# A change to a kernel

A Trainium2 kernel in raw Bass. Each change is traced through the code before it is run; then its result is given, and at the end why.

## The inputs

From the reference program:

~~~python
D_MODEL = 1024
BATCH = 1
SEQ = 1024
DEPTH = 1
DEC_BATCH = 8
DEC_SEQ = 8
PAST_LEN = 8192
PAGE_SIZE = 128
D_MIX = D_MODEL
D_S5 = D_MIX // 2
D_LRU = D_MIX - D_S5
S5_GROUP = 16
S5_GROUPS = D_S5 // S5_GROUP
S5_STATE = 64
LRU_HEADS = 8
LRU_HEAD_DIM = D_LRU // LRU_HEADS
CONV_W = 4
LRU_C = 8.0
N_MEM = 256
XA_HEADS = 4
XA_HEAD_DIM = D_MODEL // XA_HEADS
N_EXPERT_GROUPS = 4
EXPERTS_PER_GROUP = 8
N_EXPERTS = N_EXPERT_GROUPS * EXPERTS_PER_GROUP
TOP_K_IN_GROUP = 2
D_FF_EXPERT = D_MODEL // 4
EPS = 1e-6
kernel_name = "hymba_s5_rglru_hiermoe_step"
~~~

The reference program's inputs, by name, type and shape:

~~~text
x_prompt: float32 [1, 1024, 1024]
x_sample: float32 [8, 8, 1024]
mem_prompt: float32 [1, 256, 1024]
cache_mem_k: float32 [1, 8, 256, 4, 256]
cache_mem_v: float32 [1, 8, 256, 4, 256]
state_s5_re: float32 [1, 8, 32, 64]
state_s5_im: float32 [1, 8, 32, 64]
state_lru_h: float32 [1, 8, 512]
state_lru_conv: float32 [1, 8, 3, 512]
g_mix: float32 [1, 1024]
w_in: float32 [1, 1024, 1536]
s5_lam_re: float32 [1, 32, 64]
s5_lam_im: float32 [1, 32, 64]
s5_log_dt: float32 [1, 32]
s5_b_re: float32 [1, 32, 64, 16]
s5_b_im: float32 [1, 32, 64, 16]
s5_c_re: float32 [1, 32, 16, 64]
s5_c_im: float32 [1, 32, 16, 64]
s5_d: float32 [1, 32, 16]
s5_w_glu: float32 [1, 512, 512]
s5_b_glu: float32 [1, 512]
lru_conv_w: float32 [1, 4, 512]
lru_conv_b: float32 [1, 512]
lru_w_a: float32 [1, 8, 64, 64]
lru_b_a: float32 [1, 8, 64]
lru_w_x: float32 [1, 8, 64, 64]
lru_b_x: float32 [1, 8, 64]
lru_lam: float32 [1, 512]
w_out: float32 [1, 1024, 1024]
g_xa: float32 [1, 1024]
g_mem: float32 [1, 1024]
xa_w_q: float32 [1, 1024, 1024]
xa_w_k: float32 [1, 1024, 1024]
xa_w_v: float32 [1, 1024, 1024]
xa_w_o: float32 [1, 1024, 1024]
g_moe: float32 [1, 1024]
moe_w_group: float32 [1, 1024, 4]
moe_w_expert: float32 [1, 1024, 32]
moe_w_gate: float32 [1, 32, 1024, 256]
moe_w_up: float32 [1, 32, 1024, 256]
moe_w_down: float32 [1, 32, 256, 1024]
g_final: float32 [1024]
~~~

## The kernel

This version passes the check below. Parts that the changes do not touch are left out, as marked.

~~~python
import math
from contextlib import ExitStack
import concourse.bass as bass
from concourse import mybir
D = 1024
P = 128
KD = D // P
SEQ = 1024
NB, DS = 8, 8
TOK = SEQ + NB * DS
NT = (TOK + P - 1) // P
ROWS = [min(P, TOK - i * P) for i in range(NT)]
CHUNKS = [(0, 512), (512, 512), (1024, TOK - 1024)]
DH = 512
CT = DH // P
GRP, GC, GN = 32, 16, 64
GP = GRP // 2
L = 8
CK = SEQ // L
CS = CK + NB
# ... lines 21 to 29 left out
VECS = [("g_mix", 8), ("g_mem", 8), ("g_xa", 8), ("g_moe", 8), ("s5_b_glu", 4), ("s5_d", 4),
        ("lru_conv_w", 16), ("lru_conv_b", 4), ("lru_b_a", 4), ("lru_b_x", 4), ("lru_lam", 4),
        ("state_lru_h", 32)]
COL, _at = {}, 0
for _n, _k in VECS:
    COL[_n] = _at
# ... lines 36 to 39 left out
tp_full tp_free ta_full ta_free ma_full ma_free md_full md_free
act_own dve_own pool_own ident_ok std_ok xn_ok
dt_ok ang_ok trig_ok scal_ok bbar_ok gnat_ok g_read h_ok klag_ok wab_zero t_zero small_ok
par_ok spx_ok xc_ok gates_ok te_ok sqrt_arg sq_ok ylru_ok xc_read s_ok end_ok hs_ok ydc_ok yg_ok
kv_grp in_grp t_read gates_mm s_mm lru_ends kv_out small_out chunk_out ut_in kv_in ys5_ok
# ... lines 45 to 49 left out
def hybrid_layer(nc, I, O, W):
    f32, i32, u32 = mybir.dt.float32, mybir.dt.int32, mybir.dt.uint32
    ALU, ACT, AX = mybir.AluOpType, mybir.ActivationFunctionType, mybir.AxisListType
    MUL, ADD, SUB = ALU.mult, ALU.add, ALU.subtract
    ctx = ExitStack()
    with ctx:
        def sb(name, shape, dt=f32):
            return ctx.enter_context(nc.sbuf_tensor(name, shape, dt))
        sem = {n: ctx.enter_context(nc.semaphore(n)) for n in SEMS.split()}
        bank = [ctx.enter_context(nc.psum_tensor(f"bank{b}", [P, 512], f32)) for b in range(8)]
        ident = sb("ident", [P, P])
        par = sb("par", [P, 232])
        convst = par[:, 136:232].rearrange("p (s k c) -> p s k c", s=NB, k=3)
        rstd = sb("rstd", [P, 12])
        ssq = sb("ssq", [P, 12])
        m4sp, m8sp, spt = sb("m4sp", [P, 4]), sb("m8sp", [P, 4]), sb("spt", [P, 24])
        zero1 = sb("zero1", [P, 2])
        sp7 = sb("sp7", [P, 7, GP])
        pw = sb("pw", [P, 2, L + 1, GP])
        h0t = sb("h0t", [P, 2, NB, GP])
        fin = sb("fin", [P, 2, NB, GP])
        finp = sb("finp", [P, 2, GP])
        lh = sb("lh", [P, 1 + NB, CT])
        lc = sb("lc", [P, 1 + NB, 3, CT])
        rank_a = sb("arena", [P, 50960])
# ... lines 75 to 83 left out
        R_KT, R_V, R_HT, R_UT, R_GL, R_XL = 0, 2048, 4096, 12800, 17152, 21504
        R_H, R_G, R_WR, R_TMP = 25964, 30572, 34668, 42860
        kt, vv = reg(R_KT, KD, NM), reg(R_V, MT, D)
        ht = reg(R_HT, KD, TOK)
        ut, gl = reg(R_UT, CT, TOK), reg(R_GL, CT, TOK)
        XLW = 3 + SEQ + NB * (3 + DS)
        xl = reg(R_XL, CT, XLW)
        hmat = reg(R_H, 2, GP, L + 1, GC)
        gmat = reg(R_G, GP, 2, P)
        tmat = reg(R_G, GRP, P)
# ... lines 94 to 109 left out
        uch = reg(R_WR + 4096, GRP, CS)
        xc = reg(R_TMP + 300, CT, TOK)
        lru_w = [[reg(a + 1088 * s, TOK) for s in range(3)] for a in (R_TMP + 300 + 4352, R_KT)]
        cost, sint = reg(R_KT, GP, CK), reg(R_V, GP, CK)
        st = reg(R_XL, 2, GP, CS)
        wglu = reg(R_WR, CT, DH)
        rot1, rot2 = reg(R_UT + 1024, GH, CK), reg(R_UT + 2048, GH, CK)
        yd = reg(R_XL, CT, TOK)
        sig = [reg(R_WR + 2560 + 408 * s, 408) for s in range(2)]
        wab = reg(R_UT, 2, CT, P)
# ... lines 120 to 133 left out
        ptmp2 = sb('ptmp2', [P, 96])
        st_flat = reg(R_XL, 2 * GP * CS)
# ... lines 136 to 139 left out
        G_TP0 = tile_fills(10) + 4
        MA_Q = 8 + 36 + 24 + 16 + 12 + 24
        MA_PV = MA_Q
        MA_R = MA_PV + 16 + NB + NT
        TP_XA = G_TP0 + 8 + 2
        TP_P = TP_XA + 2 * NT
        TP_M = TP_P + 16 + 5 * NB
# ... lines 147 to 158 left out
        PV_DONE = [MA_PV + 3 * b + 5 for b in range(7)] + [MA_PV + 16 + NB]
# ... lines 160 to 199 left out
        def _(sp):
            for name, rows in VECS:
                sp.dma_start(parin[COL[name]:COL[name] + rows, :], I[name]).then_inc(sem["par_in"], 16)
            sp.dma_start(cstin[0:NB * 3 * CT, :], I["state_lru_conv"]).then_inc(sem["par_in"], 16)
            def load_x(n):
                if n >= 3:
                    sp.wait_ge(sem["tp_full"], tile_fills(n - 3))
# ... lines 207 to 227 left out
            sp.wait_ge(sem["ma_free"], 8)
            sp.dma_start(O["mem_k"].rearrange("(m p) d -> p m d", p=P), kst[:, :, :]).then_inc(sem["kv_out"], 16)
            sp.dma_start(O["mem_v"].rearrange("(m p) d -> p m d", p=P), vv[:, :, :]).then_inc(sem["kv_out"], 16)
            sp.wait_ge(sem["tp_free"], tile_fills(4) + 4)
            sp.dma_start(W["kt"], kt[:, :, :].rearrange("p k m -> p (k m)")).then_inc(sem["kv_out"], 16)
            sp.wait_ge(sem["ma_full"], 20)
            sp.dma_start(win[0][:, :, :], I["w_in"][:, 1024:1536].rearrange("(k p) n -> p k n", p=P)).then_inc(sem["win_in0"], 16)
            sp.wait_ge(sem["ma_free"], 8 + 24)
# ... lines 236 to 246 left out
            for s in range(L):
                sp.dma_start(tmat[16 * (L - 1 - s):16 * (L - s), :, 16 * s:P],
                             W["klag"].rearrange("c (g n) -> c g n", g=GRP)[:, :, 0:P - 16 * s]).then_inc(sem["t_in"], 16)
            sp.wait_ge(sem["ma_full"], 60)
            sp.dma_start(wglu[:, :, :], I["w_glu"].rearrange("(k p) n -> p k n", p=P)).then_inc(sem["glu_in"], 16)
            sp.wait_ge(sem["ta_free"], Y_TA0 + GRP)
# ... lines 253 to 259 left out
            sp.wait_ge(sem["small_ok"], 2)
# ... lines 261 to 265 left out
            sp.wait_ge(sem["small_ok"], 3)
# ... lines 267 to 269 left out
            sp.wait_ge(sem["ylru_ok"], CT)
            sp.dma_start(kt[:, :, :].rearrange("p k m -> p (k m)"), W["kt"]).then_inc(sem["kv_in"], 16)
            sp.dma_start(vv[:, :, :], O["mem_v"].rearrange("(m p) d -> p m d", p=P)).then_inc(sem["kv_in"], 16)
            sp.wait_ge(sem["ta_full"], Y_TA0 + GRP)
            sp.dma_start(wout[:, :, :], I["w_out"].rearrange("(k p) n -> p k n", p=P)).then_inc(sem["wout_in"], 16)
            sp.wait_ge(sem["ys5_ok"], 3 * CT)
            for g in range(2):
                sp.dma_start(xres[:, 4 * g:4 * g + 4, :], I["x"][512 * g:512 * g + 512, :].rearrange("(i p) d -> p i d", p=P)).then_inc(sem[f"x_res{g}"], 16)
            sp.dma_start(xres[0:ROWS[8], 8, :], I["x"][SEQ:TOK, :]).then_inc(sem["x_res2"], 16)
# ... lines 279 to 283 left out
            for b in range(NB):
# ... lines 285 to 304 left out
            sp.wait_ge(sem["ma_full"], MA_PV + 16 + NB)
            sp.wait_ge(sem["ma_free"], MA_PV + 16 + NB)
# ... lines 307 to 325 left out
            sp.dma_start(gfin[:, :], I["g_final"].to_broadcast([P, D])).then_inc(sem["gf_in"], 16)
# ... lines 327 to 341 left out
            sp.wait_ge(sem["kv_out"], 48)
        @block.gpsimd
        def _(pool):
# ... lines 345 to 351 left out
            nc.gpsimd.memset(par[:, 104:136], 0.0).then_inc(sem["ident_ok"], 1)
# ... lines 353 to 356 left out
            pool.dma_start(W["klag"].rearrange("c (g n) -> c g n", g=GRP), klag[0:16, :, :, :].rearrange("c a b n -> c (a b) n")).then_inc(sem["klag_out"], 16)
# ... lines 358 to 372 left out
            pool.wait_ge(sem["ma_full"], MA_PV + 16 + NB)
# ... lines 374 to 416 left out
        def _(pe):
# ... lines 418 to 427 left out
            nc.tensor.transpose(b[:, 136:232], cstin[0:96, :], ident[0:96, 0:96]).then_inc(sem["tp_full"], 1)
# ... lines 429 to 436 left out
                    last.then_inc(sem["tp_full"], 1)
            def memory(q):
                pe.wait_ge(sem[f"wkv_in{q % 3}"], 16 * (q // 3 + 1))
                for m in range(MT):
                    b = claim(MA, ma, "ma_free")
# ... lines 442 to 446 left out
            pe.wait_ge(sem["tp_free"], 5)
            memory(0)
            memory(1)
            for m in range(MT):
                pe.wait_ge(sem["ma_free"], 4)
                for hf in range(2):
                    b = claim(TP, tp, "tp_free")
                    for k in range(4):
                        c = (hf * 4 + k) * P
                        last = nc.tensor.transpose(b[:, k * P:k * P + P], kst[:, m, c:c + P], ident[:, :])
                    last.then_inc(sem["tp_full"], 1)
            for n in range(5, 8):
                norm_t(n)
            memory(2)
            memory(3)
            for n in range(8, NT + MT):
                norm_t(n)
            def project(g, slot, fills, chunks=range(3)):
                pe.wait_ge(sem[f"win_in{slot}"], fills * 16)
                for ci in chunks:
                    c0, w = CHUNKS[ci]
                    if g == 0:
                        pe.wait_ge(sem["tp_free"], HT_READY[ci])
                    for m in range(CT):
                        b = claim(MA, ma, "ma_free")
                        for k in range(KD):
                            last = nc.tensor.matmul(b[:, 0:w], win[slot][:, k, m * P:m * P + P], ht[:, k, c0:c0 + w], start=k == 0, stop=k == KD - 1)
                        last.then_inc(sem["ma_full"], 1)
            project(0, 0, 1)
            pe.wait_ge(sem["scal_ok"], 1)
            b = claim(TP, tp, "tp_free")
            for j in range(7):
                last = nc.tensor.transpose(b[:, j * GP:j * GP + GP], q16[0:GP, 11 + j, :], ident[0:GP, 0:GP])
            last.then_inc(sem["tp_full"], 1)
            pe.wait_ge(sem["bnat_in"], 16 * 18)
            for ri in range(2):
                b = claim(TP, tp, "tp_free")
                for j in range(4):
                    last = nc.tensor.transpose(b[:, j * P:j * P + P], craw[:, ri, j, :], ident[:, :])
                last.then_inc(sem["tp_full"], 1)
            pe.wait_ge(sem["state_in"], 32)
            b = claim(TP, tp, "tp_free")
# ... lines 489 to 495 stand in the diff
                    b = claim(TP, tp, "tp_free")
                    for j in range(4):
# ... lines 498 to 503 stand in the diff
                    b = claim(TA, ta, "ta_free")
                    for j in range(4):
                        gp = q * 4 + j
                        for ri in range(2):
                            last = nc.tensor.matmul(b[0:GC, j * P:j * P + P], bbar[64 * l:64 * l + 64, ri, gp, :],
                                                    hmat[64 * l:64 * l + 64, ri, gp, 0:L, :].rearrange("p t c -> p (t c)"), start=ri == 0, stop=ri == 1)
                    last.then_inc(sem["ta_full"], 1)
            project(2, 0, 2, [0])
            pe.wait_ge(sem["u_in"], 16 * L)
            for gp in range(GP):
                b = claim(MA, ma, "ma_free")
                for ri in range(2):
                    for l in range(2):
                        last = nc.tensor.matmul(b[64 * l:64 * l + 64, ri * CS:ri * CS + CS], gmat[:, gp, ri, 64 * l:64 * l + 64],
                                                uch[:, 2 * gp + l, :], start=True, stop=True)
                last.then_inc(sem["ma_full"], 1)
            project(2, 0, 2, [1, 2])
            def gates(c):
                if c == 0:
                    pe.wait_ge(sem["gate_w_in"], 64)
                    pe.wait_ge(sem["xc_ok"], CT)
                for a in range(2):
                    for c0, w in CHUNKS:
                        b = claim(MA, ma, "ma_free")
                        nc.tensor.matmul(b[:, 0:w], wab[:, a, c, :], xc[:, c, c0:c0 + w], start=True, stop=True).then_inc(sem["ma_full"], 1)
            gates(0)
# ... lines 530 to 537 stand in the diff
                    nc.tensor.matmul(b[:, o:o + CS], tmat[:, g, :], uch[:, g, :], start=True, stop=False)
                    for ri in range(2):
# ... lines 540 to 546 stand in the diff
            nc.tensor.transpose(b[0:36, 0:P], lh[:, :, :].rearrange("p s c -> p (s c)"), ident[:, :])
            nc.tensor.transpose(b[0:108, P:2 * P], lc[:, :, :, :].rearrange("p s k c -> p (s k c)"), ident[:, :]).then_inc(sem["tp_full"], 1)
            pe.wait_ge(sem["end_ok"], 1)
            b = claim(TP, tp, "tp_free")
            for ri in range(2):
                nc.tensor.transpose(b[:, ri * P:ri * P + P], fin[:, ri, :, :].rearrange("p s g -> p (s g)"), ident[:, :])
            for ri in range(2):
                last = nc.tensor.transpose(b[0:GP, (2 + ri) * P:(3 + ri) * P], finp[:, ri, :], ident[:, :])
            last.then_inc(sem["tp_full"], 1)
            pe.wait_ge(sem["glu_in"], 16)
            for c in range(CT):
                pe.wait_ge(sem["yg_ok"], c + 1)
            for t0, t1 in TSPLIT:
                for m in range(CT):
                    b = claim(MA, ma, "ma_free")
                    for k in range(CT):
                        last = nc.tensor.matmul(b[:, 0:(t1 - t0) * CS], wglu[:, k, m * P:m * P + P], yd[:, k, t0 * CS:t1 * CS], start=k == 0, stop=k == CT - 1)
                    last.then_inc(sem["ma_full"], 1)
            def resid(i, lhs, w):
                if i == 0:
                    pe.wait_ge(sem[w[1]], w[2])
                for nh in range(2):
                    b = claim(MD, md, "md_free")
                    for k in range(KD):
                        last = nc.tensor.matmul(b[0:ROWS[i], :], lhs(k, i), w[0][:, k, nh * 512:nh * 512 + 512], start=k == 0, stop=k == KD - 1)
                    last.then_inc(sem["md_full"], 1)
            def norm2_t(i, done):
                pe.wait_ge(sem["xn2_ok"], done + i + 1)
                r = ROWS[i]
                for hf in range(2):
                    b = claim(TP, tp, "tp_free")
                    for k in range(4):
                        c = (hf * 4 + k) * P
                        last = nc.tensor.transpose(b[:, k * P:k * P + r], xns[i % 2][0:r, c:c + P], ident[0:r, 0:r])
                    last.then_inc(sem["tp_full"], 1)
            def query(ci):
                c0, w = CHUNKS[ci]
                for m in range(KD):
                    b = claim(MA, ma, "ma_free")
# ... lines 586 to 588 left out
            pe.wait_ge(sem["ys5_ok"], 3 * CT)
            pe.wait_ge(sem["ylru_ok"], CT)
            for i in range(NT):
                resid(i, lambda k, i: (ut if k < CT else gl)[:, k % CT, i * P:i * P + ROWS[i]], (wout, "wout_in", 16))
# ... lines 593 to 595 left out
            pe.wait_ge(sem["tp_free"], TP_XA + 8)
            query(0)
            norm2_t(8, 0)
            pe.wait_ge(sem["tp_free"], TP_XA + 16)
            query(1)
            pe.wait_ge(sem["tp_free"], TP_XA + 18)
            query(2)
            def scores(s):
                c, h = s // XH, s % XH
                if s == 0:
                    pe.wait_ge(sem["ma_free"], MA_Q)
# ... lines 607 to 623 left out
                        last.then_inc(sem["tp_full"], 1)
                return tp.n + 1
            def sample_scores(s, ktb_n):
                pe.wait_ge(sem["tp_free"], ktb_n)
                b = claim(TA, ta, "ta_free")
                q0 = SEQ + 32 * (s // 4)
# ... lines 630 to 638 left out
                last.then_inc(sem["tp_full"], 1)
                return tp.n + 1
            def sample_pv(s, pts_n):
                pe.wait_ge(sem["tp_free"], pts_n)
                b = claim(MA, ma, "ma_free")
                for k in range(KD):
                    c0 = 32 * (k // 2) + DS * (s % 4)
                    for m in range(MT):
                        last = nc.tensor.matmul(b[:, k * DS:k * DS + DS], cache[CSLOT[s]][:, 1, m, k * P:k * P + P], pts[:, m, c0:c0 + DS], start=m == 0, stop=m == MT - 1)
                last.then_inc(sem["ma_full"], 1)
            scores(0)
            for s in range(8):
# ... lines 651 to 656 left out
                    last.then_inc(sem["tp_full"], 1)
# ... lines 658 to 663 left out
                pe.wait_ge(sem["tp_free"], ptr_n)
                h = s % XH
                for d in range(2):
                    b = claim(MA, ma, "ma_free")
# ... lines 668 to 673 left out
            sample_pv(NB - 1, sample_pt(NB - 1))
            def router(i):
                if i == 0:
                    pe.wait_ge(sem["wr_in"], 32)
                pe.wait_ge(sem["tp_free"], TP_M + 2 * i + 2)
                b = claim(MA, ma, "ma_free")
# ... lines 680 to 682 left out
            pe.wait_ge(sem["ma_free"], MA_PV + 16 + NB)
# ... lines 684 to 771 left out
        def _(act):
            own = Count()
            ma, ta = Count(), Count()
            def link(ins):
                ins.then_inc(sem["act_own"], 1)
                act.wait_ge(sem["act_own"], own.next() + 1)
# ... lines 778 to 789 left out
            for hf in range(2):
                for m in range(MT):
                    drain(MA, ma, "ma_full", kst[:, m, hf * 512:hf * 512 + 512], 512, ACT.Copy, "ma_free")
            for n in range(5, 8):
                square(n)
            for hf in range(2):
                for m in range(MT):
                    drain(MA, ma, "ma_full", vv[:, m, hf * 512:hf * 512 + 512], 512, ACT.Copy, "ma_free")
# ... lines 798 to 802 left out
            nc.scalar.activation(spt[:, 4:8], spt[:, 0:4], ACT.Exp, scale=-1.0).then_inc(sem["spx_ok"], 1)
# ... lines 804 to 808 left out
            for c0, w in CHUNKS:
                for m in range(CT):
                    if c0 < SEQ:
                        drain(MA, ma, "ma_full", xl[:, m, 3 + c0:3 + c0 + w], w, ACT.Copy, "ma_free")
                    else:
                        drain(MA, ma, "ma_full", xl[:, m, 3 + SEQ:].rearrange("p (s t) -> p s t", s=NB)[:, :, 3:],
                              lambda bk: bk[:, 0:NB * DS].rearrange("p (s t) -> p s t", s=NB), ACT.Copy, "ma_free")
            for c0, w in CHUNKS:
                for m in range(CT):
                    drain(MA, ma, "ma_full", ut[:, m, :].rearrange("p (t k) -> p t k", t=L)[:, :, c0 // L:(c0 + w) // L],
                          lambda bk: bk[:, 0:w].rearrange("p (k t) -> p t k", t=L), ACT.Copy, "ma_free")
            act.wait_ge(sem["tp_full"], G_TP0 + 8)
# ... lines 821 to 828 left out
            act.wait_ge(sem["klag_out"], 16)
            def glu_gate(chunks):
                for c0, w in chunks:
                    for m in range(CT):
                        drain(MA, ma, "ma_full", gl[:, m, c0:c0 + w], w, ACT.Gelu_apprx_tanh, "ma_free")
            glu_gate(CHUNKS[0:1])
            act.wait_ge(sem["small_ok"], 1)
            for gp in range(GP):
                drain(MA, ma, "ma_full", st[:, :, gp, :], lambda bk: bk[:, 0:2 * CS].rearrange("p (r k) -> p r k", r=2), ACT.Copy, "ma_free")
            glu_gate(CHUNKS[1:])
            def lru_gates(c):
                tr, ti, ts_ = lru_w[c % 2]
                if c == 1:
                    act.wait_ge(sem["end_ok"], 1)
                if c >= 2:
                    act.wait_ge(sem["ylru_ok"], c - 1)
                for a, dst in enumerate((tr, ti)):
                    for c0, w in CHUNKS:
                        bias = par[:, COL[("lru_b_a", "lru_b_x")[a]] + c:][:, 0:1]
                        drain(MA, ma, "ma_full", dst[:, c0:c0 + w], w, ACT.Sigmoid, "ma_free", bias=bias)
                act.wait_ge(sem["ma_free"], ma.n + 1)
                link(nc.scalar.activation(ts_[:, :], tr[:, :], ACT.Tanh, scale=m4sp[:, c:c + 1]))
                nc.scalar.activation(tr[:, :], tr[:, :], ACT.Exp, scale=m8sp[:, c:c + 1]).then_inc(sem["te_ok"], 1)
            def lru_root(c):
                ts_ = lru_w[c % 2][2]
                act.wait_ge(sem["sqrt_arg"], c + 1)
                nc.scalar.activation(ts_[:, :], ts_[:, :], ACT.Sqrt, scale=-1.0).then_inc(sem["sq_ok"], 1)
            def s5_out(g0, g1):
                for g in range(g0, g1):
                    n = ta.next()
                    act.wait_ge(sem["ta_full"], n + 1)
                    nc.scalar.activation(uch[:, g, :], bank[TA[n % 2]][:, 0:CS], ACT.Copy).then_inc(sem["ta_free"], 1)
            act.wait_ge(sem["spx_ok"], 2)
            lru_gates(0)
            s5_out(0, 4)
            lru_root(0)
            s5_out(4, GRP // 2)
# ... lines 866 to 875 stand in the diff
            for j, (t0, t1) in enumerate(TSPLIT):
                for m in range(CT):
                    i = j * CT + m
                    if i >= 2:
                        act.wait_ge(sem["ys5_ok"], i - 1)
                    drain(MA, ma, "ma_full", sig[i % 2][:, 0:(t1 - t0) * CS], (t1 - t0) * CS, ACT.Sigmoid, "ma_free",
                          bias=par[:, COL["s5_b_glu"] + m:COL["s5_b_glu"] + m + 1])
            def square2(i, done, junk_):
                r = ROWS[i]
                act.wait_ge(sem["md_free"], 2 * done + 2 * i + 2)
                link(nc.scalar.activation(junk_[0:r, :], xres[0:r, i, :], ACT.Square, accum_out=ssq[0:r, i:i + 1]))
                nc.scalar.activation(rstd[0:r, i:i + 1], ssq[0:r, i:i + 1], ACT.Sqrt, scale=1.0 / D, bias=zero1[0:r, 1:2]).then_inc(sem["sq2_ok"], 1)
            for i in range(NT):
                square2(i, 0, junk2)
            for c0, w in CHUNKS:
                for m in range(KD):
                    drain(MA, ma, "ma_full", qq[:, m, c0:c0 + w], w, ACT.Copy, "ma_free")
            def exps(s):
                for j in range(2):
                    act.wait_ge(sem["mx_ok"], 2 * s + j + 1)
                    if s >= 2 and j == 0:
                        act.wait_ge(sem["tp_full"], TP_P + 2 + (7 * (s - 2) - 1 if s > 2 else 0))
                    n = ta.next()
                    for t in range(2):
                        q_ = (2 * s + j) % 4 * 2 + t
                        ins = nc.scalar.activation(prob[s % 2][:, 2 * j + t, :], bank[TA[n % 2]][:, t * NM:t * NM + NM], ACT.Exp,
                                                   scale=XD ** -0.5, bias=smx[:, q_:q_ + 1], accum_out=srs[:, q_:q_ + 1])
                        if t == 0:
                            link(ins)
                    ins.then_inc(sem["ta_free"], 1)
            def sample_out(s):
                drain(MA, ma, "ma_full", h2[:, :, SEQ + DS * s:SEQ + DS * s + DS],
                      lambda bk: bk[:, 0:KD * DS].rearrange("p (k t) -> p k t", k=KD), ACT.Copy, "ma_free")
            exps(0)
            for s in range(8):
                if s + 1 < 8:
                    exps(s + 1)
                for d in range(2):
                    drain(MA, ma, "ma_full", h2[:, 2 * (s % XH) + d, 512 * (s // XH):512 * (s // XH) + 512], 512, ACT.Copy, "ma_free")
# ... lines 915 to 920 left out
            sample_out(NB - 1)
            act.wait_ge(sem["consts_ok"], 1)
            for i in range(NT + 2):
                if i < NT:
                    square2(i, NT, junk3)
                if i >= 2:
                    drain(MA, ma, "ma_full", lg[0:ROWS[i - 2], i - 2, :], NG + NE, ACT.Copy, "ma_free")
# ... lines 928 to 976 left out
        def _(dve):
# ... lines 978 to 980 left out
            def link(*ins):
                for i in ins:
                    i.then_inc(sem["dve_own"], 1)
                    own.next()
                dve.wait_ge(sem["dve_own"], own.n + 1)
            def cmul(o, a, b, t, neg=False):
                link(V.tensor_tensor(o[0], a[0], b[0], MUL), V.tensor_tensor(t[0], a[1], b[1], MUL),
                     V.tensor_tensor(o[1], a[0], b[1], MUL), V.tensor_tensor(t[1], a[1], b[0], MUL))
                link(V.tensor_tensor(o[0], o[0], t[0], SUB), V.tensor_tensor(o[1], o[1], t[1], ADD))
            def full():
                n = tp.next()
                dve.wait_ge(sem["tp_full"], n + 1)
                return bank[TP[n % 2]]
            b = full()
            V.tensor_copy(par[:, 0:NVEC], b[:, 0:NVEC]).then_inc(sem["dve_own"], 1)
            own.next()
            V.tensor_copy(par[:, 136:232], b[:, 136:232]).then_inc(sem["tp_free"], 1)
            dve.wait_ge(sem["dve_own"], own.n + 1)
            dve.wait_ge(sem["tp_free"], 1)
            lam = par[:, COL["lru_lam"]:COL["lru_lam"] + 4]
            V.tensor_scalar(spt[:, 20:24], lam, -1.0, 0.0, MUL, ALU.max).then_inc(sem["par_ok"], 1)
            V.scalar_tensor_tensor(spt[:, 0:4], lam, -1.0, lam, MUL, ALU.max).then_inc(sem["par_ok"], 1)
# ... lines 1003 to 1007 left out
            def gain(col, r, out_cols):
                for hf in range(2):
                    b = full()
                    V.tensor_tensor(out_cols(hf), b[:, :].rearrange("p (k t) -> p k t", k=4)[:, :, 0:r],
                                    par[:, col + 4 * hf:col + 4 * hf + 4].unsqueeze(2).to_broadcast([P, 4, r]), MUL).then_inc(sem["tp_free"], 1)
            def evac(n):
                if n < MT:
                    gain(COL["g_mem"], P, lambda hf: mt_[:, 4 * hf:4 * hf + 4, n * P:n * P + P])
                else:
                    i = n - MT
                    gain(COL["g_mix"], ROWS[i], lambda hf: ht[:, 4 * hf:4 * hf + 4, i * P:i * P + ROWS[i]])
# ... lines 1019 to 1027 left out
                            V.tensor_copy(kt[:, 4 * hf:4 * hf + 4, m * P:m * P + P], b[:, :].rearrange("p (k t) -> p k t", k=4)).then_inc(sem["tp_free"], 1)
            dve.wait_ge(sem["spx_ok"], 1)
            z, s_, s2, acc = spt[:, 4:8], spt[:, 8:12], spt[:, 12:16], spt[:, 16:20]
# ... lines 1031 to 1039 left out
            link(V.tensor_tensor(acc, acc, spt[:, 20:24], ADD))
# ... lines 1041 to 1044 left out
            dtb = ptmp[0:GP, 256:258].unsqueeze(2).to_broadcast([GP, 2, GN])
# ... lines 1046 to 1070 left out
                link(V.scalar_tensor_tensor(q[16], q[15], 2.0, q[16], MUL, MUL))
                link(V.tensor_tensor(q[15], q[18], q[19], SUB))
            link(V.tensor_tensor(q[18], q[15], q[15], MUL), V.tensor_tensor(q[19], q[16], q[16], MUL))
            link(V.tensor_tensor(q[18], q[18], q[19], ADD))
            link(V.tensor_scalar(q[18], q[18], -0.5, 1.5, MUL, ADD))
            link(V.tensor_tensor(q[15], q[15], q[18], MUL))
            V.tensor_tensor(q[16], q[16], q[18], MUL).then_inc(sem["scal_ok"], 1)
            b = full()
            V.tensor_copy(sp7[:, :, :], b[:, 0:7 * GP].rearrange("p (j g) -> p j g", j=7)).then_inc(sem["tp_free"], 1)
            dve.wait_ge(sem["tp_free"], tp.n + 1)
            dve.wait_ge(sem["ma_full"], 8)
            for ri in range(2):
                b = full()
                bv = b[:, :].rearrange("p (g l c) -> p g l c", l=2, c=GC)
                link(V.tensor_copy(cnat[0:64, ri, :, :], bv[0:64, :, 0, :]))
                V.tensor_copy(cnat[64:128, ri, :, :], bv[64:128, :, 1, :]).then_inc(sem["tp_free"], 1)
            b = full()
            V.tensor_copy(h0t[:, :, :, :], b[:, 0:256].rearrange("p (r s g) -> p r s g", r=2, s=NB)).then_inc(sem["tp_free"], 1)
            dve.wait_ge(sem["tp_free"], tp.n + 1)
            link(V.memset(pw[:, 0, 0, :], 1.0), V.memset(pw[:, 1, 0, :], 0.0), V.tensor_copy(pw[:, :, 1, :], sp7[:, 0:2, :]))
            for m in (1, 2, 4):
                cmul([pw[:, r, m + 1:2 * m + 1, :] for r in range(2)], [pw[:, r, 1:m + 1, :] for r in range(2)],
                     [pw[:, r, m:m + 1, :].to_broadcast([P, m, GP]) for r in range(2)],
                     [ptmp[:, 64 * r:64 * r + 16 * m].rearrange("p (m g) -> p m g", m=m) for r in range(2)])
            dve.wait_ge(sem["bnat_in"], 16 * 18)
            cmul([bbar[:, r, :, :] for r in range(2)], [bnat[:, r, :, :] for r in range(2)],
                 [sp7[:, 2 + r, :].unsqueeze(2).to_broadcast([P, GP, GC]) for r in range(2)],
                 [hmat[:, r, :, 0, :] for r in range(2)])
            dve.wait_ge(sem["kv_out"], 48)
            for h in range(GP // GH):
                gs = slice(h * GH, h * GH + GH)
                sh = [P, GH, L + 1, GC]
                cv = [cnat[:, r, gs, :].unsqueeze(2).to_broadcast(sh) for r in range(2)]
                pv = [pw[:, r, :, gs].rearrange("p t g -> p g t").unsqueeze(3).to_broadcast(sh) for r in range(2)]
                hr, hi = hmat[:, 0, gs, :, :], hmat[:, 1, gs, :, :]
                link(V.tensor_tensor(hr, cv[0], pv[0], MUL), V.tensor_tensor(htmp[:, :, :, :], cv[1], pv[1], MUL))
                link(V.tensor_tensor(hr, hr, htmp[:, :, :, :], SUB))
                link(V.tensor_tensor(hi, cv[0], pv[1], MUL), V.tensor_tensor(htmp[:, :, :, :], cv[1], pv[0], MUL))
# ... lines 1109 to 1114 stand in the diff
                bv = [bbar[:, r, gs, :].unsqueeze(2).to_broadcast(sh) for r in range(2)]
                pv = [pw[:, r, 0:L, gs].rearrange("p t g -> p g t").unsqueeze(3).to_broadcast(sh) for r in range(2)]
                if h == 1:
                    dve.wait_ge(sem["tp_full"], G_TP0 + 4)
                gr, gi = gnat[:, 0, :, :, :], gnat[:, 1, :, :, :]
                link(V.tensor_tensor(gr, bv[0], pv[0], MUL), V.tensor_tensor(gtmp[:, :, :, :], bv[1], pv[1], MUL))
                link(V.tensor_tensor(gr, gr, gtmp[:, :, :, :], SUB))
# ... lines 1122 to 1161 stand in the diff
            sv = [st[:, r, :, CK:].rearrange("p g s -> p s g") for r in range(2)]
            w8 = [rot[r][:, 0, :].rearrange("p (s g) -> p s g", s=NB) for r in range(2)]
            cmul([fin[:, r, :, :] for r in range(2)], [h0t[:, r, :, :] for r in range(2)], a8, w8)
            link(V.tensor_tensor(fin[:, 0, :, :], fin[:, 0, :, :], sv[0], ADD), V.tensor_tensor(fin[:, 1, :, :], fin[:, 1, :, :], sv[1], ADD))
            for h in range(GP // GH):
                gs = slice(h * GH, h * GH + GH)
                s0, s1 = st[:, 0, gs, 0:CK], st[:, 1, gs, 0:CK]
                co, si = cost[:, gs, :], sint[:, gs, :]
                for sgn in (0, 1):
                    link(V.tensor_tensor(rot[0][:, :, :], s0, si, MUL), V.tensor_tensor(rot[1][:, :, :], s1, si, MUL))
                    link(V.tensor_tensor(s0, s0, co, MUL), V.tensor_tensor(s1, s1, co, MUL))
                    link(V.tensor_tensor(s0, s0, rot[1][:, :, :], (ADD, SUB)[sgn]), V.tensor_tensor(s1, s1, rot[0][:, :, :], (SUB, ADD)[sgn]))
                    if sgn == 0:
                        link(*[V.tensor_tensor_scan(st[:, r, g, 0:CK], sp7[:, 6, g:g + 1].to_broadcast([P, CK]), st[:, r, g, 0:CK], 0.0, MUL, ADD)
                               for g in range(h * GH, h * GH + GH) for r in range(2)])
            V.tensor_copy(finp[:, :, :], st[:, :, :, CK - 1]).then_inc(sem["end_ok"], 1)
            dve.wait_ge(sem["end_ok"], 1)
            link(V.tensor_copy(st[:, 0, :, CK - 1:CS - 1], h0t[:, 0, :, :].rearrange("p s g -> p g s")),
                 V.tensor_copy(st[:, 1, :, CK - 1:CS - 1], h0t[:, 1, :, :].rearrange("p s g -> p g s")))
            V.tensor_copy(spt[:, 0:1], spt[:, 0:1]).then_inc(sem["hs_ok"], 1)
            for c in range(CT):
                xcc = xc[:, c, :]
                tr, ti, ts_ = lru_w[c % 2]
                dve.wait_ge(sem["te_ok"], c + 1)
                link(V.tensor_tensor(xcc, xcc, ti[:, :], MUL), V.tensor_scalar(tr[:, :], tr[:, :], 0.5, 0.5, MUL, ADD))
                link(V.scalar_tensor_tensor(ti[:, :], ts_[:, :], -1.0, tr[:, :], ADD, MUL))
                link(V.scalar_tensor_tensor(tr[:, :], ti[:, :], 2.0, tr[:, :], ADD, MUL))
                V.scalar_tensor_tensor(ti[:, :], ts_[:, :], 1.0, tr[:, :], ADD, MUL).then_inc(sem["sqrt_arg"], 1)
                dve.wait_ge(sem["sq_ok"], c + 1)
                link(V.scalar_tensor_tensor(ts_[:, :], ts_[:, :], 2.0, tr[:, :], MUL, MUL))
                link(V.tensor_tensor(ts_[:, :], ts_[:, :], xcc, MUL))
                a0 = ti[:, SEQ:].rearrange("p (s t) -> p s t", s=NB)[:, :, 0]
                b0 = ts_[:, SEQ:].rearrange("p (s t) -> p s t", s=NB)[:, :, 0]
                hl = par[:, COL["state_lru_h"]:COL["state_lru_h"] + NB * CT].rearrange("p (s c) -> p s c", s=NB)[:, :, c]
                link(V.tensor_tensor(spt[:, 8:16], a0, hl, MUL))
                link(V.tensor_tensor(b0, b0, spt[:, 8:16], ADD), V.memset(a0, 0.0))
                link(V.tensor_tensor_scan(xcc, ti[:, :], ts_[:, :], 0.0, MUL, ADD))
                link(V.tensor_copy(lh[:, 0:1, c], xcc[:, SEQ - 1:SEQ]), V.tensor_copy(lh[:, 1:, c], xcc[:, SEQ:].rearrange("p (s t) -> p s t", s=NB)[:, :, DS - 1]))
                if c == 0:
                    dve.wait_ge(sem["ma_free"], 60)
                V.tensor_tensor(gl[:, c, :], gl[:, c, :], xcc, MUL).then_inc(sem["ylru_ok"], 1)
            V.tensor_copy(spt[:, 0:1], spt[:, 0:1]).then_inc(sem["lru_ends"], 1)
            b = full()
            link(V.tensor_copy(xl_t[0:36, 0:P], b[0:36, 0:P]))
            V.tensor_copy(xl_t[0:108, P:2 * P], b[0:108, P:2 * P]).then_inc(sem["tp_free"], 1)
            dve.wait_ge(sem["tp_free"], tp.n + 1)
            V.tensor_copy(spt[:, 0:1], spt[:, 0:1]).then_inc(sem["small_ok"], 1)
            b = full()
            link(V.tensor_copy(s5_t[:, 0:2, :], b[:, 0:2 * P].rearrange("p (j n) -> p j n", j=2)))
            V.tensor_copy(s5_t[0:GP, 2:4, :], b[0:GP, 2 * P:].rearrange("p (j n) -> p j n", j=2)).then_inc(sem["tp_free"], 1)
            dve.wait_ge(sem["tp_free"], tp.n + 1)
            V.tensor_copy(spt[:, 0:1], spt[:, 0:1]).then_inc(sem["small_ok"], 1)
            dve.wait_ge(sem["y_in"], 16)
            dve.wait_ge(sem["ut_in"], 16)
            for c in range(CT):
                V.scalar_tensor_tensor(yd[:, c, :], ut[:, c, :], par[:, COL["s5_d"] + c:COL["s5_d"] + c + 1], yd[:, c, :], MUL, ADD).then_inc(sem["ydc_ok"], 1)
            dve.wait_ge(sem["yg_ok"], CT)
            for j, (t0, t1) in enumerate(TSPLIT):
                for m in range(CT):
                    i = j * CT + m
                    dve.wait_ge(sem["ma_free"], 84 + i + 1)
# ... lines 1223 to 1238 left out
                    dve.wait_ge(sem["tp_full"], (TP_M if done else TP_XA) + 2 * (i - 1))
# ... lines 1240 to 1242 left out
            def gain2(i, col):
                gain(COL[col], ROWS[i], lambda hf: h2[:, 4 * hf:4 * hf + 4, i * P:i * P + ROWS[i]])
# ... lines 1245 to 1250 left out
            taf.n = Y_TA0 + GRP - 1
# ... lines 1252 to 1261 left out
            def shares(s, fills):
                for j in range(2):
# ... lines 1264 to 1267 left out
                    V.tensor_tensor(pj, pj, srs[:, q_:q_ + 2].unsqueeze(2).to_broadcast([P, 2, NM]), MUL).then_inc(sem["pn_ok"], 1)
# ... lines 1269 to 1272 left out
                        V.tensor_copy(ktb[:, 4 * hf:4 * hf + 4, m * P:m * P + P], b[:, :].rearrange("p (k t) -> p k t", k=4)).then_inc(sem["tp_free"], 1)
            def sample_pts():
                b = full()
                V.tensor_copy(pts[:, :, :], b[:, 0:2 * P].rearrange("p (m c) -> p m c", m=2)).then_inc(sem["tp_free"], 1)
# ... lines 1277 to 1281 left out
                                  b[:, :].rearrange("p (t m c) -> p t m c", t=2, m=2)).then_inc(sem["tp_free"], 1)
# ... lines 1283 to 1301 left out
            dve.wait_ge(sem["ma_free"], MA_R)
# ... lines 1303 to 1310 left out
            V.tensor_tensor(g8[:, :, 0:4], g8[:, :, 0:4], m8[:, :, 0:1].to_broadcast([P, NT, 4]), SUB).then_inc(sem["lg_ok"], 1)
            pen = otmp[:, :, 0, 0:4]
            link(V.tensor_tensor(pen, iota[:, 0:4].unsqueeze(1).to_broadcast([P, NT, 4]), gs_.unsqueeze(2).to_broadcast([P, NT, 4]), ALU.is_equal))
            link(V.tensor_scalar(pen, pen, 1.0, -NEG, SUB, MUL))
            link(V.tensor_tensor(le[:, :, :].rearrange("p i (g e) -> p i g e", g=NG), lg[:, :, NG:].rearrange("p i (g e) -> p i g e", g=NG),
                                 pen.unsqueeze(3).to_broadcast([P, NT, NG, NE // NG]), ADD))
# ... lines 1317 to 1323 left out
            link(V.tensor_tensor(flat(oh[:, :, :, :]), iota[:, 0:NE].unsqueeze(1).to_broadcast([P, 2 * NT, NE]),
                                 cm(4).unsqueeze(2).to_broadcast([P, 2 * NT, NE]), ALU.is_equal))
# ... lines 1326 to 1341 left out
            link(V.tensor_tensor(otmp[:, :, :, :], oh[:, :, :, :], b[:, 0:NT * NE].rearrange("p (i e) -> p i e", e=NE).unsqueeze(2).to_broadcast([P, NT, 2, NE]), MUL))
# ... lines 1343 to 1351 left out
            link(V.tensor_tensor(flat(otmp[:, :, :, :]), flat(oh[:, :, :, :]), cnt[:, 3, :].unsqueeze(1).to_broadcast([P, 2 * NT, NE]), MUL))
# ... lines 1353 to 1358 left out
            link(V.tensor_tensor(r48f, iota[:, 0:SLOTS].unsqueeze(1).to_broadcast([P, 2 * NT, SLOTS]), tile.unsqueeze(2).to_broadcast([P, 2 * NT, SLOTS]), ALU.is_equal))
            V.tensor_tensor(r48f, r48f, val[:, :, :].rearrange("p i c -> p (i c)").unsqueeze(2).to_broadcast([P, 2 * NT, SLOTS]), MUL).then_inc(sem["r48_ok"], 1)
            dve.wait_ge(sem["xn2_st0"], 80)
            dve.wait_ge(sem["xn2_st1"], 64)
            for i in range(NT):
                if i == 8:
                    dve.wait_ge(sem["md_full"], 38)
                V.tensor_tensor(ro[i % 8][:, :, :], iota[:, :].unsqueeze(1).to_broadcast([P, 2, P]),
                                rk.rearrange("p (i c) -> p i c", c=2)[:, i, :].unsqueeze(2).to_broadcast([P, 2, P]), ALU.is_equal).then_inc(sem["ro_ok"], 1)
# ... lines 1368 to 1381 left out
            link(V.tensor_tensor(ovt[0:1, :, :], cnt[0:1, 2, :].unsqueeze(1).to_broadcast([1, 16, NE]), iota[0:1, 0:16].unsqueeze(2).to_broadcast([1, 16, NE]), ALU.is_le))
# ... lines 1383 to 1385 left out
            def rows(b, done):
                for hf in range(2):
                    dve.wait_ge(*done(hf))
                    V.tensor_tensor(xgt[b % 2][:, 4 * hf:4 * hf + 4, :], bank[hf][:, :].rearrange("p (k t) -> p k t", k=4),
                                    par[:, COL["g_moe"] + 4 * hf:COL["g_moe"] + 4 * hf + 4].unsqueeze(2).to_broadcast([P, 4, P]), MUL).then_inc(*done(2 + hf))
# ... lines 1391 to 1447 left out
def kernel(**inputs):
# ... lines 1449 to 1460 left out
    I = {"x": dram_in("x", _np.concatenate([a["x_prompt"].reshape(SEQ, D), a["x_sample"].reshape(NB * DS, D)])),
# ... lines 1462 to 1466 left out
         "b": [dram_in("b_" + r, a["s5_b_" + r].reshape(GP, P, GC)).rearrange("g p c -> p g c") for r in ("re", "im")],
         "c": [dram_in("c_" + r, a["s5_c_" + r].reshape(GRP * GC, GN)) for r in ("re", "im")],
         "state_s5": [dram_in("state_s5_" + r, a["state_s5_" + r].reshape(NB * GP, P)) for r in ("re", "im")],
         "state_lru_conv": dram_in("state_lru_conv", a["state_lru_conv"].reshape(NB * 3 * CT, P)),
         "w_q": dram_in("w_q", a["xa_w_q"][0]), "w_o": dram_in("w_o", a["xa_w_o"][0]), "w_out": dram_in("w_out", a["w_out"][0]),
         "ck": dram_in("ck", a["cache_mem_k"].reshape(NB * NM, D)), "cv": dram_in("cv", a["cache_mem_v"].reshape(NB * NM, D)),
# ... lines 1473 to 1476 left out
        I[name] = dram_in(name, a[name].reshape(rows, P))
    for key, name in (("w_a", "lru_w_a"), ("w_x", "lru_w_x")):
        v = dram_in(name, a[name].reshape(CT, 2, 64, 64))
        I[key] = [v[:, h, :, :].rearrange("c i j -> i c j") for h in range(2)]
    shapes = [("y_p", (1, SEQ, D)), ("y_s", (NB, DS, D)), ("mem_k", (1, 1, NM, XH, XD)), ("mem_v", (1, 1, NM, XH, XD)),
              ("s5_re_p", (1, 1, GRP, GN)), ("s5_im_p", (1, 1, GRP, GN)), ("lru_h_p", (1, 1, DH)), ("lru_c_p", (1, 1, 3, DH)),
              ("s5_re_s", (1, NB, GRP, GN)), ("s5_im_s", (1, NB, GRP, GN)), ("lru_h_s", (1, NB, DH)), ("lru_c_s", (1, NB, 3, DH))]
    flat = {"y_p": (SEQ, D), "y_s": (NB * DS, D), "mem_k": (NM, D), "mem_v": (NM, D), "s5_re_p": (GP, P), "s5_im_p": (GP, P),
            "lru_h_p": (CT, P), "lru_c_p": (3 * CT, P), "s5_re_s": (NB * GP, P), "s5_im_s": (NB * GP, P),
            "lru_h_s": (NB * CT, P), "lru_c_s": (NB * 3 * CT, P)}
    O = {n: nc.dram_tensor("out_" + n, flat[n], f32, kind="ExternalOutput").ap() for n, _ in shapes}
    O["s5_p"], O["s5_s"] = [O["s5_re_p"], O["s5_im_p"]], [O["s5_re_s"], O["s5_im_s"]]
    W = {n: nc.dram_tensor("work_" + n, s, f32, kind="Internal").ap()
         for n, s in (("u", (DH, TOK)), ("y", (DH, TOK)), ("klag", (GC, GRP * P)), ("kt", (P, KD * NM)), ("xn", (TOK, D)), ("moe", (2 * TOK, D)))}
# ... lines 1491 to 1493 left out
~~~

## The check

Each version is built for the chip and then run in the instruction-level simulator with its race detector on. The run must end, and the outputs must be finite and agree with the reference within bounds. A version can fail by a data race, a semaphore race, a deadlock, NaN or inf, wrong values, a read of memory that it has not written, or a refusal by the build. The simulator fills memory that was never written with NaN and refuses most reads of bytes that still belong to an earlier tile.

## Change 1, to the kernel above

~~~diff
--- before.py
+++ after.py
@@ -489,7 +489,7 @@
             for ri in range(2):
                 last = nc.tensor.transpose(b[:, ri * P:ri * P + P], stin[ri], ident[:, :])
             last.then_inc(sem["tp_full"], 1)
-            project(1, 1, 1)
+            project(1, 1, 1, [0])
             for h in range(GP // GH):
                 pe.wait_ge(sem["gnat_ok"], h + 1)
                 for q in range(GH * 2 // 4):
@@ -498,6 +498,8 @@
                         gp, ri = (q * 4 + j) // 2, (q * 4 + j) % 2
                         last = nc.tensor.transpose(b[:, j * P:j * P + P], gnat[:, ri, gp, :, :].rearrange("p t c -> p (t c)"), ident[:, :])
                     last.then_inc(sem["tp_full"], 1)
+                if h == 0:
+                    project(1, 1, 1, [1, 2])
             pe.wait_ge(sem["h_ok"], 1)
             for q in range(4):
                 for l in range(2):
@@ -530,8 +532,8 @@
             pe.wait_ge(sem["hs_ok"], 1)
             pe.wait_ge(sem["t_in"], 16 * L)
             for gp in range(GP):
-                if gp == GP // 2:
-                    gates(1)
+                if gp in (8, 12):
+                    gates(gp // 4 - 1)
                 for l in range(2):
                     b = claim(TA, ta, "ta_free")
                     g, o = 2 * gp + l, 0
@@ -540,7 +542,6 @@
                         last = nc.tensor.matmul(b[:, o + 1:o + CS], hmat[64 * l:64 * l + 64, ri, gp, 1:L + 1, :].rearrange("p t c -> p (t c)"),
                                                 st[64 * l:64 * l + 64, ri, gp, 0:CS - 1], start=False, stop=ri == 1)
                     last.then_inc(sem["ta_full"], 1)
-            gates(2)
             gates(3)
             pe.wait_ge(sem["lru_ends"], 1)
             b = claim(TP, tp, "tp_free")
@@ -866,10 +867,13 @@
             lru_gates(1)
             s5_out(GRP // 2, GRP // 2 + 4)
             lru_root(1)
-            s5_out(GRP // 2 + 4, GRP)
-            for c in (2, 3):
-                lru_gates(c)
-                lru_root(c)
+            s5_out(GRP // 2 + 4, GRP // 2 + 8)
+            lru_gates(2)
+            s5_out(GRP // 2 + 8, GRP - 4)
+            lru_root(2)
+            s5_out(GRP - 4, GRP)
+            lru_gates(3)
+            lru_root(3)
             for c in range(CT):
                 act.wait_ge(sem["ydc_ok"], c + 1)
                 nc.scalar.activation(yd[:, c, :], yd[:, c, :], ACT.Gelu_apprx_tanh).then_inc(sem["yg_ok"], 1)
@@ -1109,6 +1113,37 @@
                 link(V.scalar_tensor_tensor(hi.rearrange("p g t c -> p (g t c)"), hi.rearrange("p g t c -> p (g t c)"), -1.0,
                                             htmp[:, :, :, :].rearrange("p g t c -> p (g t c)"), MUL, SUB))
             V.tensor_copy(spt[:, 0:1], spt[:, 0:1]).then_inc(sem["h_ok"], 1)
+            def conv_and_phases():
+                dve.wait_ge(sem["ma_free"], 20)
+                xs = [xl[:, c, 3 + SEQ:].rearrange("p (s t) -> p s t", s=NB) for c in range(CT)]
+                for c in range(CT):
+                    link(V.memset(xl[:, c, 0:3], 0.0), V.tensor_copy(xs[c][:, :, 0:3], convst[:, :, :, c]))
+                    link(V.tensor_copy(lc[:, 0, :, c], xl[:, c, SEQ:SEQ + 3]), V.tensor_copy(lc[:, 1:, :, c], xs[c][:, :, DS:DS + 3]))
+                    xcs = xc[:, c, SEQ:].rearrange("p (s t) -> p s t", s=NB)
+                    cw = [par[:, COL["lru_conv_w"] + 4 * k + c:COL["lru_conv_w"] + 4 * k + c + 1] for k in range(4)]
+                    cb = par[:, COL["lru_conv_b"] + c:COL["lru_conv_b"] + c + 1]
+                    link(V.tensor_scalar(xc[:, c, 0:SEQ], xl[:, c, 0:SEQ], cw[0], cb, MUL, ADD),
+                         V.tensor_scalar(xcs, xs[c][:, :, 0:DS], cw[0], cb, MUL, ADD))
+                    for k in range(1, 4):
+                        a_ = V.scalar_tensor_tensor(xc[:, c, 0:SEQ], xl[:, c, k:k + SEQ], cw[k], xc[:, c, 0:SEQ], MUL, ADD)
+                        b_ = V.scalar_tensor_tensor(xcs, xs[c][:, :, k:k + DS], cw[k], xcs, MUL, ADD)
+                        link(a_, b_)
+                    V.tensor_copy(spt[:, 0:1], spt[:, 0:1]).then_inc(sem["xc_ok"], 1)
+                    dve.wait_ge(sem["xc_ok"], c + 1)
+                dve.wait_ge(sem["kv_out"], 48)
+                tab = [cost, sint]
+                ph = [ptmp2[:, 16 * r:16 * r + 16] for r in range(2)]
+                pt = [ptmp2[:, 32 + 16 * r:48 + 16 * r] for r in range(2)]
+                p2 = [ptmp2[:, 64 + 16 * r:80 + 16 * r] for r in range(2)]
+                link(V.memset(cost[:, :, 0:1], 1.0), V.memset(sint[:, :, 0:1], 0.0), V.tensor_copy(ph[0], sp7[:, 4, :]), V.tensor_copy(ph[1], sp7[:, 5, :]))
+                k = 1
+                while k < CK:
+                    w = [st_flat[:, r * 1024:r * 1024 + GP * k].rearrange("p (g k) -> p g k", g=GP) for r in range(2)]
+                    cmul([t[:, :, k:2 * k] for t in tab], [t[:, :, 0:k] for t in tab], [a.unsqueeze(2).to_broadcast([P, GP, k]) for a in ph], w)
+                    cmul(p2, ph, ph, pt)
+                    link(V.tensor_copy(ph[0], p2[0]), V.tensor_copy(ph[1], p2[1]))
+                    k *= 2
+                V.tensor_copy(spt[:, 0:1], spt[:, 0:1]).then_inc(sem["small_ok"], 1)
             for h in range(GP // GH):
                 gs = slice(h * GH, h * GH + GH)
                 sh = [P, GH, L, GC]
@@ -1122,40 +1157,12 @@
                 link(V.tensor_tensor(gi, bv[0], pv[1], MUL), V.tensor_tensor(gtmp[:, :, :, :], bv[1], pv[0], MUL))
                 V.tensor_tensor(gi, gi, gtmp[:, :, :, :], ADD).then_inc(sem["gnat_ok"], 1)
                 dve.wait_ge(sem["gnat_ok"], h + 1)
+                if h == 0:
+                    conv_and_phases()
                 for f in range(4):
                     b = full()
                     gp = h * GH + 2 * f
                     V.tensor_copy(gmat[:, gp:gp + 2, :, :].rearrange("p g r n -> p (g r n)"), b[:, :]).then_inc(sem["tp_free"], 1)
-            dve.wait_ge(sem["ma_free"], 20)
-            xs = [xl[:, c, 3 + SEQ:].rearrange("p (s t) -> p s t", s=NB) for c in range(CT)]
-            for c in range(CT):
-                link(V.memset(xl[:, c, 0:3], 0.0), V.tensor_copy(xs[c][:, :, 0:3], convst[:, :, :, c]))
-                link(V.tensor_copy(lc[:, 0, :, c], xl[:, c, SEQ:SEQ + 3]), V.tensor_copy(lc[:, 1:, :, c], xs[c][:, :, DS:DS + 3]))
-                xcs = xc[:, c, SEQ:].rearrange("p (s t) -> p s t", s=NB)
-                cw = [par[:, COL["lru_conv_w"] + 4 * k + c:COL["lru_conv_w"] + 4 * k + c + 1] for k in range(4)]
-                cb = par[:, COL["lru_conv_b"] + c:COL["lru_conv_b"] + c + 1]
-                link(V.tensor_scalar(xc[:, c, 0:SEQ], xl[:, c, 0:SEQ], cw[0], cb, MUL, ADD),
-                     V.tensor_scalar(xcs, xs[c][:, :, 0:DS], cw[0], cb, MUL, ADD))
-                for k in range(1, 4):
-                    a_ = V.scalar_tensor_tensor(xc[:, c, 0:SEQ], xl[:, c, k:k + SEQ], cw[k], xc[:, c, 0:SEQ], MUL, ADD)
-                    b_ = V.scalar_tensor_tensor(xcs, xs[c][:, :, k:k + DS], cw[k], xcs, MUL, ADD)
-                    link(a_, b_)
-                V.tensor_copy(spt[:, 0:1], spt[:, 0:1]).then_inc(sem["xc_ok"], 1)
-                dve.wait_ge(sem["xc_ok"], c + 1)
-            dve.wait_ge(sem["kv_out"], 48)
-            tab = [cost, sint]
-            ph = [ptmp2[:, 16 * r:16 * r + 16] for r in range(2)]
-            pt = [ptmp2[:, 32 + 16 * r:48 + 16 * r] for r in range(2)]
-            p2 = [ptmp2[:, 64 + 16 * r:80 + 16 * r] for r in range(2)]
-            link(V.memset(cost[:, :, 0:1], 1.0), V.memset(sint[:, :, 0:1], 0.0), V.tensor_copy(ph[0], sp7[:, 4, :]), V.tensor_copy(ph[1], sp7[:, 5, :]))
-            k = 1
-            while k < CK:
-                w = [st_flat[:, r * 1024:r * 1024 + GP * k].rearrange("p (g k) -> p g k", g=GP) for r in range(2)]
-                cmul([t[:, :, k:2 * k] for t in tab], [t[:, :, 0:k] for t in tab], [a.unsqueeze(2).to_broadcast([P, GP, k]) for a in ph], w)
-                cmul(p2, ph, ph, pt)
-                link(V.tensor_copy(ph[0], p2[0]), V.tensor_copy(ph[1], p2[1]))
-                k *= 2
-            V.tensor_copy(spt[:, 0:1], spt[:, 0:1]).then_inc(sem["small_ok"], 1)
             dve.wait_ge(sem["u_out"], 16)
             dve.wait_ge(sem["ma_free"], 52)
             a8 = [pw[:, r, L, :].unsqueeze(1).to_broadcast([P, NB, GP]) for r in range(2)]
~~~

### Trace

1. The hunks in order.
 - PE: `project(1, 1, 1)` becomes chunk `[0]` before the gnat transposes.
 - PE: chunks `[1, 2]` follow the h = 0 transposes. Touches `win[1]`, `ht`, MA and TP banks, `ma_free`, `tp_free`.
 - PE: `gates` is called at gp 8 and 12, touching `wab`, `xc`, MA and TA.
 - PE: the trailing `gates(2)` goes.
 - ACT: `lru_gates(2)` and `lru_root(2)` move among the `s5_out` slices, touching `lru_w`, `uch`, `te_ok`, `sqrt_arg`, `ylru_ok`.
 - DVE: the conv and phase-table code becomes `conv_and_phases()`.
 - DVE: it is called after `gnat_ok` 1, before the h = 0 evacuations; the old copy is removed. Touches `xl`, `xc`, `lc`, `cost`, `sint`, `st_flat`, `ptmp2`, `xc_ok`, `small_ok`.

2. MA fill order. Memory gives 8 fills, project(0) 12 (to 20), project(1) 12 (to 32), project(2) chunk 0 gives 4 (36), the S matmuls 16 (52), project(2) rest 8 (60), gates 24 (84). Splitting project(1) keeps the order chunk 0, 1, 2 with four m each, because no other MA claim falls between. ACT drains `ut` over `CHUNKS` in that same order. Constants 20, 32, 52, 60 and 84 still name the same events.

3. TP fill order. PE fills four banks for h = 0 and four for h = 1; DVE takes `for f in range(4)` per h, as before. The count at `G_TP0 + 4` is unchanged, and `project` claims no TP bank.

4. Can PE and DVE wait on each other? PE reaches h = 0 after `gnat_ok` 1, fills two TP banks (`bank[TP[n % 2]]`), and its third claim waits for a `tp_free` that comes only after `conv_and_phases` ends. Chunks `[1, 2]` are stuck behind it too. Inside the function the foreign waits are `ma_free` 20 and `kv_out` 48. Fill 20 belongs to project(0), which PE issued in full earlier; ACT drains `xl` without needing project(1). `kv_out` 48 was already met before the H loop. So DVE proceeds, frees TP, and PE goes on to chunks 1 and 2.

5. ACT then waits `act.wait_ge(sem["tp_full"], G_TP0 + 8)`, after twelve `ut` drains. PE fills chunks 1 and 2 before the h = 1 transposes, and ACT has not yet reached that wait while draining them. DVE's h = 1 `gnat` needs only `tp_full` G_TP0+4. No cycle. SP's `ma_free` 32 wait also resolves later; the inputs needed before it (`state_in`, `bnat_in`) are awaited by PE ahead of project(1), as formerly.

6. Does conv read finished data? It reads `xl` after `ma_free` 20, all twelve `xl` drains. `convst` and `par` were written at the start, and `sp7` before H. The waits that stood in the removed block (`ma_free` 20, `xc_ok` c+1, `kv_out` 48) all travelled with it.

7. What could the earlier writes overwrite? Spans in floats: `cost` 0..2048, `sint` 2048..4096, `st_flat` 21504..23552, `xc` 43160..47512. `hmat` is 25964..30572 and `gmat` 30572..34668, both clear. `win` ends at 42860 if it fills R_WR. `st_flat` covers `xl` only after conv's links. Project(1) still reads `ht` 4096..12800 and writes `ut` 12800..17152, neither touched.

8. The live neighbours for h = 1 are `bbar`, `pw`, `gnat` and `gtmp`. `pw` is its own tensor. In the earlier version conv ran on DVE while PE could still be reading `bbar` for the lag matmuls, with no wait between, so a passing `bbar` lies outside conv's targets. `gnat` and `gtmp` are different: formerly they were dead by conv, now h = 0 of `gnat` is being transposed and h = 1 is written afterwards.

9. Their declarations (lines 94 to 109) are left out. Printed hints: ACT waits for all eight gnat transposes before the lag section, and waits `klag_out` before writing `gl`. That fits `klag` (4096 floats) in the R_GL span 17152..21504 with `gnat` (2 × 8 × 8 × 16 = 2048) underneath it. `gtmp` 1024 and `htmp` 1152 would also fit there: 4224 of 4352. None of conv's targets lies in that span. The addresses themselves stay unseen, so this remains the main residual doubt rather than a found fault.

10. Gate order. `gp // 4 - 1` gives 1 at gp 8 and 2 at gp 12; `gates(3)` comes last. PE has made 16 Y fills before gates(1), 24 before gates(2), 32 before gates(3). ACT consumes 4 + 12 = 16, then `lru_gates(1)`; 4 + 4 = 24, then `lru_gates(2)`; 4 + 4 = 32, then `lru_gates(3)`. The two engines agree exactly, so neither blocks on the wrong pool.

11. Could `lru_gates(2)` stall for ever? It waits `ylru_ok` 1. DVE's c = 0 needs `te_ok` 1, `sq_ok` 1 and `ma_free` 60, all supplied before ACT gets there. `lru_root(2)` waits `sqrt_arg` 3: DVE's c = 1 has `sq_ok` 2 from `lru_root(1)`, and c = 2 has `te_ok` 3. `lru_gates(3)` waits `ylru_ok` 2, likewise reachable. DVE needs nothing from PE in this loop.

12. Work slots: c = 2 reuses `lru_w[0]` after `ylru_ok` 1, c = 3 reuses `lru_w[1]` after `ylru_ok` 2; DVE's linked chain has finished with them by then. DVE rewrites `xc[:, c]` only after `te_ok` c+1, which follows ACT's drains of that gate's matmuls. gates(2) reads `xc[:, 2]`, still unmodified.

13. `wab` lies in the head of `ut`. The reload counted by `ut_in` sits in left-out lines, but gates(2) and gates(3) formerly followed the last Y fill; one now does so, which only shortens that exposure.

14. Semaphores: `xc_ok` and `small_ok` are still incremented by DVE alone, in the same sequence; ACT's `small_ok` 1 still precedes its writes of `st` over `st_flat`. The Trainium skill's PSUM page warns that two engines meeting in one bank and quadrant collide; the claim counts on MA, TA and TP still separate each fill from its drain. New operands are the same instructions moved, so legality does not change.

15. Weighing: no printed line leads to a cycle, a miscount or an unordered access. The riskiest new access is the early write of `xc`, `cost` and `sint` while `gnat` is live; the printed waits suggest separate spans but do not prove it. The next is `lru_gates(2)` between Y slices, closed by `act.wait_ge(sem["ylru_ok"], c - 1)` and the matching 24-fill position. The forecast is a pass.

Verdict before the run: it passes the check (chance of passing: 82 in 100).

### Result

The version failed with a data race.

~~~text
RaceCondition: Single-core race (core 0)
READ(arena) without proper synchronization with prior op WRITE(arena) which is DVE instruction #343, but this READ is only synchronized with DVE instructions through #342.
Prior Instruction I-5448 : DVE TensorCopy wait:S[tp_full]>=38 out=[dt.float32@arena_set+33644:[[50960, 128], [1, 512]]] in=[dt.float32@bank1_set:[[512, 128], [1, 512]]]  update:S[tp_free]++1
Current Instruction I-1650 :  PE Matmult wait:S[ma_free]>=47 out=[dt.float32@bank2_set:[[512, 64], [1, 136]]] in=[dt.float32@arena_set+42028:[[50960, 128], [1, 136]], dt.float32@arena_set+33644:[[50960, 128], [1, 64]]] start_tensor_calc=True stop_tensor_calc=True tile_size=(128, 64) tile_position=(0, 0) 
~~~

## Trying a fix

The current instruction is PE's S matmul for `gp` 12: 33644 is `R_G` + 12 * 256, and 42028 is `uch` row 24. The prior one is DVE's `gmat` copy for h = 1, f = 2, the seventh gnat fill. PE's eighth claim proves only six copies, through #342. Formerly `small_ok` 1 followed every copy; ACT waited for it before draining S, and `ma_free` passed that order to PE from `gp` 2. Calling `conv_and_phases()` at h == 0 puts `small_ok` before the h = 1 copies, so `gp` 12 to 15 lose it. PE must wait for all eight copies. `tp_free` at `G_TP0 + 8` counts them: 31 earlier fills plus 8 is 39. Waiting before the S loop covers both pairs and keeps the conv code early.

~~~diff
--- before.py
+++ after.py
@@ -513,4 +513,5 @@
             project(2, 0, 2, [0])
             pe.wait_ge(sem["u_in"], 16 * L)
+            pe.wait_ge(sem["tp_free"], G_TP0 + 8)
             for gp in range(GP):
                 b = claim(MA, ma, "ma_free")
~~~

The wait orders all `gmat` copies before the first S matmul. DVE reaches them without S results, because its `ma_free` 52 wait stands after them, so no cycle appears. No later TP fill exists until `lru_ends`, so 39 is exact. What remains is the unprinted placement of `gnat` and `gtmp`: if they share bytes with `xc` or the phase tables, wrong values could still show. That and an unseen ordering through `small_ok` are the main risks. Chance of passing: 84 in 100.

The patched version passed the check.

The patched version passed, so the added wait closes the reported race and the check finds no further fault; it was not run on a chip. It is a cure that gives up a little overlap: S matmuls for gp 0 to 11, already ordered, now wait for the last two copies as well. The forecast's worry about `gnat` and `gtmp` rested on unprinted declarations, and no wrong values appeared.

## Why change 1 failed

The Trainium skill's architecture overview gives the rule that decides the case: engines run in parallel and are ordered only through semaphores, so unsynchronized access to the same memory is a real hazard. Before the change, the `small_ok` increment after the copies, carried to PE by ACT's drains, protected the last two. After it, that increment comes before the copies and nothing else orders the last two, so a chip could read stale `gmat`; whether its timing would expose this was not tested.

The trace in hindsight. Step 14 stopped short at "`xc_ok` and `small_ok` are still incremented by DVE alone, in the same sequence". That holds for the increments among themselves, but their place relative to the `gmat` copies changed. Step 6 listed the waits that moved with the block, but not who relied on its increment. Only the protection of `st_flat` was checked.

No step asked what orders `gmat[:, gp, ri, 64 * l:64 * l + 64]` after its copies. Step 3 recounted the TP fills and stopped there. The printed lines were enough to ask it: the removed `V.tensor_copy(spt[:, 0:1], spt[:, 0:1]).then_inc(sem["small_ok"], 1)` stood after the copies, and ACT's wait preceded the `st` drains.

Step 11 is also false in "DVE needs nothing from PE in this loop": `dve.wait_ge(sem["ma_free"], 60)` depends on PE's fills through ACT. That slip did not decide the case. Step 15's "no printed line leads to a cycle, a miscount or an unordered access" is false too: the printed lines leave the copies for gp 12 to 15 unordered before the S matmuls.

To carry over. When a block that raises a semaphore is moved earlier past writes on its engine, list every access to the same bytes that was ordered after those writes through that semaphore, including by way of another engine. With two rotating banks, the last fill's claim does not cover the last two evacuations.
